# A change to a kernel

A Trainium2 kernel in Tile. Each change is traced through the code before it is run; then its result is given, and at the end why.

## The inputs

From the reference program:

~~~python
D_MODEL = 1024
BATCH = 1
SEQ = 2048
DEPTH = 1
DEC_BATCH = 8
DEC_SEQ = 4
PAST_LEN = 8192
PAGE_SIZE = 128
D_SSM = 512
SSM_GROUP = 16
N_GROUPS = D_SSM // SSM_GROUP
STATE_DIM = 64
N_HEADS = 8
N_KV = 2
HEAD_DIM = 64
Q_GROUP = N_HEADS // N_KV
D_ATTN = N_HEADS * HEAD_DIM
KV_DIM = N_KV * HEAD_DIM
WINDOW = 128
BLOCK = WINDOW
D_FF = 2816
CONV_W = 3
LN_EPS = 1e-5
ALPHA = (2 * DEPTH) ** 0.25
BETA = (8 * DEPTH) ** -0.25
D_IN = D_SSM + D_ATTN + 2 * KV_DIM + 2 * D_MODEL
SPLITS = [D_SSM, D_SSM + D_ATTN, D_SSM + D_ATTN + KV_DIM, D_SSM + D_ATTN + 2 * KV_DIM, D_SSM + D_ATTN + 2 * KV_DIM + D_MODEL]
kernel_name = 'hybrid_s5_swa_sink_convglu_deepnorm_step'
~~~

The reference program's inputs, by name, type and shape:

~~~text
x_prompt: float32 [1, 2048, 1024]
x_sample: float32 [8, 4, 1024]
cache_k_win: float32 [1, 8, 128, 2, 64]
cache_v_win: float32 [1, 8, 128, 2, 64]
state_ssm_re: float32 [1, 8, 32, 64]
state_ssm_im: float32 [1, 8, 32, 64]
state_ffn_conv: float32 [1, 8, 2, 2816]
w_in: float32 [1, 1024, 3328]
ssm_lam_re: float32 [1, 32, 64]
ssm_lam_im: float32 [1, 32, 64]
ssm_log_dt: float32 [1, 32]
ssm_b_re: float32 [1, 32, 64, 16]
ssm_b_im: float32 [1, 32, 64, 16]
ssm_c_re: float32 [1, 32, 16, 64]
ssm_c_im: float32 [1, 32, 16, 64]
ssm_d: float32 [1, 512]
w_glu: float32 [1, 512, 2048]
attn_sinks: float32 [1, 8]
w_attn_br: float32 [1, 512, 1024]
w_o: float32 [1, 1024, 1024]
ln1_g: float32 [1, 1024]
ln1_b: float32 [1, 1024]
w_up: float32 [1, 1024, 5632]
conv_w: float32 [1, 3, 2816]
conv_b: float32 [1, 2816]
w_down: float32 [1, 2816, 1024]
ln2_g: float32 [1, 1024]
ln2_b: float32 [1, 1024]
~~~

## The kernel

This version passes the check below. Parts that the changes do not touch are left out, as marked.

~~~python
import math
from contextlib import ExitStack
import concourse.bass as bass
import concourse.tile as tile
from concourse import mybir
from concourse._compat import with_exitstack
F32 = mybir.dt.float32
F32R = mybir.dt.float32r
I32 = mybir.dt.int32
AF = mybir.ActivationFunctionType
OP = mybir.AluOpType
PSUM = bass.MemoryType.PSUM
DRAM = bass.MemoryType.DRAM
DM, SEQ, TB = 1024, 2048, 512
NBLK = SEQ // TB
SPB = 1
DFF, NF = 2816, 22
NS = 32
# ... lines 19 to 35 stand in the diff
GELU_A = 0.044715
GELU_S = math.sqrt(2.0 / math.pi)
def fills(fn):
    fn.fills = True
    return fn
class Background:
    def __init__(self):
        self.now = 0
        self.todo = []
        self.n = 0
    def add(self, at, fn, order=0):
        self.todo.append((self.now + at, -order, self.n, getattr(fn, "fills", False), fn))
        self.n += 1
    def chain(self, at, stages, gap=1):
        for i, fn in enumerate(stages):
            for f in fn if isinstance(fn, tuple) else (fn,):
                if f is not None:
                    self.add(at + i * gap, f, i)
    def tick(self):
        due = sorted((x for x in self.todo if x[0] <= self.now), key=lambda x: (x[3], x[0], x[1], x[2]))
        self.todo = [x for x in self.todo if x[0] > self.now]
        self.now += 1
        for x in due:
            x[4]()
    def drain(self):
        while self.todo:
            self.tick()
@with_exitstack
def tile_hybrid_layer(ctx: ExitStack, tc: tile.TileContext,
                      x_prompt, x_sample, cache_k, cache_v, st_re, st_im, st_conv,
                      w_in, lam_re, lam_im, log_dt, b_re, b_im, c_re, c_im, d_skip,
                      w_glu, sinks, w_br, w_o, ln1_g, ln1_b, w_up, conv_w, conv_b, w_down, ln2_g, ln2_b,
                      y_p, y_s, kwin_p, vwin_p, kwin_s, vwin_s, re_p, im_p, re_s, im_s, conv_p, conv_s):
    nc = tc.nc
    V, A, G, T, SP = nc.vector, nc.scalar, nc.gpsimd, nc.tensor, nc.sync
    const = ctx.enter_context(tc.tile_pool(name="const", bufs=1))
    pool = ctx.enter_context(tc.tile_pool(name="act", bufs=1))
    wp = ctx.enter_context(tc.tile_pool(name="wts", bufs=1))
    small = ctx.enter_context(tc.tile_pool(name="small", bufs=1))
    psum = ctx.enter_context(tc.tile_pool(name="psum", bufs=1, space=PSUM))
    dram = ctx.enter_context(tc.tile_pool(name="dram", bufs=1, space=DRAM))
    ctx.enter_context(tc.manual_schedule())
    cnt = [0]
    def uid(s):
        cnt[0] += 1
        return f"{s}_{cnt[0]}"
    def S(name, cols=512, dt=F32):
        return pool.tile([128, cols], dt, name=uid(name), tag="s", bufs=SLOTS)
    def P(name="ps", shape=(128, 512)):
        return psum.tile(list(shape), F32, name=uid(name), tag="p", bufs=8)
    def sm(name, cols, bufs=8):
        return small.tile([128, cols], F32, name=uid(name), tag=f"sm{cols}", bufs=bufs)
    def act(out, in_, func=AF.Identity, scale=1.0, bias=0.0, **kw):
        if func is AF.Identity and not isinstance(bias, bass.AP) and bias == 0.0 and not isinstance(scale, bass.AP):
            A.activation(out, in_, AF.Copy, scale=scale, **kw)
        else:
            A.activation(out, in_, func, scale=scale, bias=bias, **kw)
    def stt(out, a, s, b, op0, op1, eng=V, **kw):
        eng.scalar_tensor_tensor(out, a, s, b, op0=op0, op1=op1, **kw)
    def tt(out, a, b, op, eng=V):
        eng.tensor_tensor(out, a, b, op=op)
    def ts(out, a, s1, s2=None, op0=OP.mult, op1=None, eng=V):
        if op1 is None:
            eng.tensor_scalar(out, a, s1, None, op0=op0)
        else:
            eng.tensor_scalar(out, a, s1, s2, op0=op0, op1=op1)
    def u_cols(w, r0, kk, c0, m):
        return lambda t: [(t.rearrange("p (k m) -> p k m", k=kk),
                           w[r0:r0 + 128 * kk, c0:c0 + m].rearrange("(k p) m -> p k m", p=128))]
    def unit_src(key):
        k = key[0]
        if k == "u":
            return u_cols(w_in, key[1] * 256, 2, 0, 512)
        if k == "k":
            return u_cols(w_in, 0, 8, 1024, 128)
        if k == "v":
            return u_cols(w_in, 0, 8, 1152, 128)
        if k == "q":
            return lambda t: [(t.rearrange("p (k h m) -> p k h m", k=8, h=2)[:, :, h, :],
                               w_in[:, 512 + h * 256 + key[1] * 64:512 + h * 256 + key[1] * 64 + 64]
                               .rearrange("(k p) m -> p k m", p=128)) for h in range(2)]
        if k == "gs":
            return u_cols(w_in, 0, 8, 1280 + key[1] * 128, 128)
        if k == "ga":
            return u_cols(w_in, 0, 8, 2304 + key[1] * 128, 128)
        if k == "glu":
            return lambda t: [(t.rearrange("p (k h m) -> p k h m", k=4, h=2)[:, :, h, :],
                               w_glu[:, h * DM + key[1] * 128:h * DM + key[1] * 128 + 128]
                               .rearrange("(k p) m -> p k m", p=128)) for h in range(2)]
        if k == "br":
            return lambda t: [(t[64 * h:64 * h + 64].rearrange("p (k m) -> p k m", k=4),
                               w_br[256 * h:256 * h + 256, key[1] * 256:key[1] * 256 + 256]
                               .rearrange("(k p) m -> p k m", p=64)) for h in range(2)]
        if k == "wo":
            return u_cols(w_o, key[2] * 256, 2, key[1] * 512, 512)
        if k == "ua":
            return u_cols(w_up, 0, 8, key[1] * 128, 128)
        if k == "ug":
            return u_cols(w_up, 0, 8, DFF + key[1] * 128, 128)
        if k == "dn":
            return u_cols(w_down, (GROUPS[key[1]][0] + 2 * key[3]) * 128, 2, key[2] * 512, 512)
        raise KeyError(key)
    order = []
    for b in range(NBLK):
        order += [("u", i) for i in range(4)] + [("k",), ("v",)]
# ... lines 141 to 149 stand in the diff
                order += [("ua", f), ("ug", f)]
            order += [("dn", g, h, i) for h in range(2) for i in range((f1 - f0) // 2)]
    class Weights:
        def __init__(self):
            self.raw, self.ready = {}, {}
            self.pos = self.dmas = self.splits = 0
        def load_to(self, n):
            while self.dmas < min(n, len(order)):
                t = wp.tile([128, 1024], F32, name=uid("wr"), tag="wr", bufs=3)
                for d, s in unit_src(order[self.dmas])(t):
                    SP.dma_start(d, s)
                self.raw[self.dmas] = t
                self.dmas += 1
        def split_to(self, n, eng=None):
            while self.splits < min(n, len(order)):
                t = self.raw.pop(self.splits)
                hi = wp.tile([128, 1024], F32R, name=uid("wh"), tag="wh", bufs=4)
                lo = wp.tile([128, 1024], F32R, name=uid("wl"), tag="wl", bufs=4)
                act(hi, t)
                e = eng or (G if self.splits % 3 == 2 and self.splits > 24 else V)
                tt(lo, t, hi.bitcast(F32), OP.subtract, eng=e)
                self.ready[self.splits] = (hi, lo)
                self.splits += 1
        def ahead(self):
            self.load_to(self.pos + 4)
            self.split_to(self.pos + 3)
        def order_key(self):
            return order[self.pos - 1] if self.pos else None
        def get(self, key, held=0):
            assert order[self.pos] == key, (order[self.pos], key)
            i = self.pos
            self.pos += 1
            self.load_to(i + 4)
            self.split_to(i + min(3, 4 - held))
            return self.ready.pop(i)
    W = Weights()
    bg = Background()
    def ws_unit(hi, lo, kk, xh, xl, cols, psl=None, late=False, part=(0, None)):
        psl = psl or [P() for _ in cols]
        ops = [(k, w, x) for k in range(kk) for w, x in ((hi, xh), (hi, xl), (lo, xh))]
        if late:
            ops = ([(k, hi, xh) for k in range(kk)] + [(k, lo, xh) for k in range(kk)]
                   + [(k, hi, xl) for k in range(kk)])
        for i, (k, w, x) in list(enumerate(ops))[part[0]:part[1]]:
            for ps, (c0, n) in zip(psl, cols):
                T.matmul(ps[:, :n], w[:, k, :], x[k][:, c0:c0 + n], start=(i == 0), stop=(i == len(ops) - 1))
        return psl
    def tok_mm(ps, ah, al, wh, wl, first, last, m):
        T.matmul(ps[:m], ah, wh, start=first, stop=False)
        T.matmul(ps[:m], ah, wl, start=False, stop=False)
        T.matmul(ps[:m], al, wh, start=False, stop=last)
    def sample_mm(ps, a, wh, wl, first, last):
# ... lines 202 to 206 left out
    def wide(n):
        t = [S("sp", 512, F32R) for _ in range((n + 7) // 8)]
# ... lines 209 to 247 left out
        ps = P()
# ... lines 249 to 256 left out
    for ct in range(4):
        for n in TABS:
            tabs[n, ct] = dram.tile([128, 512], F32, name=f"tab_{n}_{ct}")
# ... lines 260 to 266 left out
    def ssm_tables():
# ... lines 268 to 275 left out
        for r, src in enumerate((b_re, b_im)):
            SP.dma_start(bl4[:, r], src.rearrange("(a g) p c -> (g p) a c", g=2))
        cl = S("cl")
        for r, src in enumerate((c_re, c_im)):
# ... lines 280 to 432 left out
        def tile_steps(ct):
            A0, A1 = 4 * ct, 4 * ct + 4
# ... lines 435 to 438 left out
            def repeated(m, r, n):
                v = m[r][:, ct * 128:(ct + 1) * 128].rearrange("p (a c) -> p a c", c=16)
# ... lines 441 to 448 left out
            def into():
# ... lines 450 to 452 left out
                D.br = [S("brep"), S("brep")]
                for r in range(2):
                    act(xwv[r][:, :, 3, :], repeated(bm, r, 1)[:, :, 0, :])
                    act(D.br[r].rearrange("p (a s c) -> p a s c", s=4, c=16), repeated(bm, r, 4))
                cmul1(xwv[0][:, :, 0:3, :], xwv[1][:, :, 0:3, :], bm, pw3, 3,
                      D.s[:, 0:384].rearrange("p (a s c) -> p a s c", s=3, c=16))
            def out():
# ... lines 460 to 462 left out
                for r, nm in enumerate(("cr", "ci")):
                    made[nm, ct] = D.cw[r]
                    bg.add(2, lambda d=tabs[nm, ct], t=D.cw[r]: SP.dma_start(d, t))
            @fills
            def products():
                for r, nm in enumerate(("xr", "xi")):
# ... lines 469 to 473 left out
                    made[nm, ct] = o
                    bg.add(2, lambda d=tabs[nm, ct], t=o: SP.dma_start(d, t))
                D.ps = P()
                psv = D.ps.rearrange("p (a g t c) -> p a g t c", a=4, g=2, t=4)
                c0 = [c_[:, ct * 128:(ct + 1) * 128] for c_ in (cm[0], cneg)]
                for a in range(4):
                    for r in range(2):
                        T.matmul(psv[:, a, :, 0, :], D.br[r][:, a * 128:(a + 1) * 128], c0[r][:, a * 32:(a + 1) * 32],
                                 start=(r == 0), stop=(r == 1))
                    for r in range(2):
                        T.matmul(psv[:, a, :, 1:4, :], D.br[r][:, a * 128:(a + 1) * 128],
                                 D.cw[r].rearrange("p (a g t c) -> p a g t c", a=4, g=2, t=4)[:, a, :, 0:3, :],
                                 start=(r == 0), stop=(r == 1))
            def same():
# ... lines 488 to 497 left out
                made["tp", ct] = tp
                bg.add(2, lambda: SP.dma_start(tabs["tp", ct], tp))
                D.__dict__.clear()
            def phases():
# ... lines 502 to 514 left out
                made["er", ct], made["ei", ct] = er, ei
                bg.add(3, lambda: SP.dma_start(tabs["er", ct], er))
                bg.add(3, lambda: SP.dma_start(tabs["ei", ct], ei))
            return [into, out, products, same], phases
        steps = [(1, c_transposed)]
        gen = parameters()
        for i in range(5):
            steps.append((2 + i, lambda: next(gen, None)))
        steps.append((6, first_phases))
        for ct in range(4):
            fs, ph = tile_steps(ct)
            steps += [(CT0[ct] + i, f) for i, f in zip(TS, fs)]
            steps.append((CT0[ct] + TP, ph))
        return steps
# ... lines 529 to 531 left out
    def x_load(B, halves=(0, 1)):
# ... lines 533 to 538 left out
        if B.sp:
# ... lines 540 to 554 left out
        ps = P()
        for i in range(n):
            T.matmul(ps[:, 0:128], ident, mask[:, 0, :], start=True, stop=True)
    def x_split(B, k):
        if B.sp and k == 0:
            B.xs = wide(8)
        ps = P()
# ... lines 562 to 564 left out
        hi, lo = S("xh", 544, F32R), S("xl", 544, F32R)
        act(hi[:, 0:512], ps)
        tt(lo[:, 0:512], ps, hi[:, 0:512].bitcast(F32), OP.subtract)
        if B.sp:
            p2 = P()
            transpose_to(p2[:, 0:32], B.xin[4, h][0:32, c * 128:(c + 1) * 128], 32)
            act(hi[:, 512:544], p2[:, 0:32])
            act(B.xs[k][:, 0:32], p2[:, 0:32])
            tt(lo[:, 512:544], p2[:, 0:32], hi[:, 512:544].bitcast(F32), OP.subtract)
            tt(B.xs[k][:, 32:64], p2[:, 0:32], hi[:, 512:544].bitcast(F32), OP.subtract)
        B.xh[k], B.xl[k] = hi, lo
    def split(B, src, scale=None, name="z", own=None):
        n = 512 if own is not None else B.n
        hi, lo = S(name + "h", 544, F32R), S(name + "l", 544, F32R)
        if scale is None:
            act(hi[:, 0:n], src[:, 0:n])
            tt(lo[:, 0:n], src[:, 0:n], hi[:, 0:n].bitcast(F32), OP.subtract)
        else:
            act(hi[:, 0:n], src[:, 0:n], scale=scale)
            stt(lo[:, 0:n], src[:, 0:n], scale, hi[:, 0:n].bitcast(F32), OP.mult, OP.subtract)
# ... lines 585 to 588 left out
        return hi, lo
    def ssm_chain(B, ct):
        C = Blk()
        C.t = {}
        def load(names):
            for n in names:
                if B.b == 0:
                    C.t[n] = made.pop((n, ct))
                else:
                    C.t[n] = S("tb" + n)
                    SP.dma_start(C.t[n], tabs[n, ct])
        def load_in():
            load(("xr", "xi", "er", "ei"))
        def load_out():
            load(("cr", "ci", "tp"))
        @fills
        def s0():
            ps = P()
            for a in range(4):
                g = 8 * ct + 2 * a
                transpose_to(ps[:, a * 128:(a + 1) * 128], uT[:, g:g + 2].rearrange("p g s c -> p (g s c)"), 128)
            C.u = S("uP", 544)
            C.w = 136 if B.sp else 128
            C.uv = C.u[:, 0:4 * C.w].rearrange("p (a k) -> p a k", a=4)
            act(C.uv[:, :, 0:128], ps.rearrange("p (a k) -> p a k", a=4))
            if B.sp:
                ps = P()
                for a in range(4):
                    transpose_to(ps[:, a * 8:(a + 1) * 8], B.usT[ct][0:8, a * 128:(a + 1) * 128], 8)
                act(C.uv[:, :, 128:136], ps[:, 0:32].rearrange("p (a k) -> p a k", a=4))
        na = 1 if B.sp else 2
        @fills
        def s1():
            C.x = []
            for h in range(4 // na):
                ps = P()
                xv = ps[:, 0:2 * na * C.w].rearrange("p (a r k) -> p a r k", a=na, r=2)
                for a in range(na):
                    for r, n in enumerate(("xr", "xi")):
# ... lines 628 to 633 left out
        def s2():
            C.m = []
            if B.sp:
                C.xs = sm("xs", 64, 4)
                xs = C.xs.rearrange("p (r a k) -> p a r k", r=2, a=4)
            for h in range(2):
# ... lines 640 to 642 left out
                for i in range(0, 2, na):
# ... lines 644 to 646 left out
                    if B.sp:
# ... lines 648 to 651 left out
        def s3():
            for h in range(2):
                t1, t2, v1, v2 = C.m[h]
                for a in range(2):
                    gp = 4 * ct + 2 * h + a
# ... lines 657 to 659 left out
        def s4():
            C.h = []
            for h in range(2):
# ... lines 663 to 665 left out
                gp = 4 * ct + 2 * h
# ... lines 667 to 675 left out
        def s5():
# ... lines 677 to 684 left out
            C.y = ps
            if B.sp:
                ps = P()
                ops = ((lambda a: C.uv[:, a, 128:136], "tp"), (lambda a: B.h0[:, 0, 4 * ct + a, :], "cr"),
                       (lambda a: B.h0[:, 1, 4 * ct + a, :], "ci"))
                for i, (lhs, n) in enumerate(ops):
                    for a in range(4):
                        T.matmul(ps[32 * a:32 * a + 8, 0:128], lhs(a), C.t[n][:, a * 128:(a + 1) * 128],
                                 start=(i == 0), stop=(i == 2))
                C.ysp = ps
        def s6():
            C.yk = S("yk")
            act(C.yk.rearrange("p (t g c) -> p g t c", t=4, c=16), C.y.rearrange("p (g t c) -> p g t c", t=4, c=16))
            if B.sp:
                C.yks = S("yks")
                for a in range(4):
                    act(C.yks[0:8].rearrange("p (t a g c) -> p a g t c", t=4, a=4, g=2)[:, a],
                        C.ysp[32 * a:32 * a + 8, 0:128].rearrange("p (g t c) -> p g t c", t=4, c=16))
                sl = slice(4 * ct, 4 * ct + 4)
                h0, hn = B.h0, B.hn
                f = lambda r: a4[:, r, sl][:, :, None].to_broadcast([128, 4, 8])
                t1 = sm("hs", 32, 2)[:, :].rearrange("p (a b) -> p a b", a=4)
                for r in range(2):
                    xs = C.xs[:, r * 32:(r + 1) * 32].rearrange("p (a b) -> p a b", a=4)
                    tt(t1, h0[:, r, sl, :], f(0), OP.mult)
                    tt(hn[:, r, sl, :], t1, xs, OP.add)
                    tt(t1, h0[:, 1 - r, sl, :], f(1), OP.mult)
                    tt(hn[:, r, sl, :], hn[:, r, sl, :], t1, OP.add if r else OP.subtract)
        @fills
        def s7():
            ps = P()
            for t in range(4):
                transpose_to(ps[:, t * 128:(t + 1) * 128], C.yk[:, t * 128:(t + 1) * 128], 128)
            C.yt = ps
            if B.sp:
                ps = P()
                for t in range(4):
                    transpose_to(ps[:, t * 8:(t + 1) * 8], C.yks[0:8, t * 128:(t + 1) * 128], 8)
                C.yts = ps
        def s8():
            n = B.n
            y = S("y", 544)
            act(y[:, 0:512].rearrange("p (k t) -> p t k", t=4), C.yt.rearrange("p (t k) -> p t k", t=4))
            if B.sp:
                act(y[:, 512:544], C.yts[:, 0:32])
            q = S("yq", 544)
            act(q[:, 0:n], y[:, 0:n], AF.Square)
            stt(q[:, 0:n], q[:, 0:n], 1.0 / GELU_A, y[:, 0:n], OP.add, OP.mult)
            C.yy, C.q = y, q
        def s9():
            n, y, q = B.n, C.yy, C.q
            act(q[:, 0:n], q[:, 0:n], AF.Tanh, scale=GELU_S * GELU_A)
# ... lines 737 to 743 stand in the diff
        mk = mask[:, 2:4] if first else mask[:, 0:2]
        mk = mk.rearrange("p a k -> p (a k)")
        @fills
        def a0():
            C.s = [P(), P()]
            for j in range(4):
                o = C.s[j // 2][:, (j % 2) * 256:(j % 2) * 256 + 256]
                q = B.q[j][kv][:, qb * 128:(qb + 1) * 128]
                ks = slice(qb * 128, qb * 128 + 256)
                T.matmul(o, q, kh[kv][:, ks], start=True, stop=False)
                T.matmul(o, q, kl[kv][:, ks], start=False, stop=True)
        def a1():
            C.p = [S("pp"), S("pp")]
            C.nm = sm("nm", 4)
            for j in range(4):
                h = 4 * kv + j
                V.tensor_tensor_reduce(out=C.p[j // 2][:, (j % 2) * 256:(j % 2) * 256 + 256],
                                       in0=C.s[j // 2][:, (j % 2) * 256:(j % 2) * 256 + 256], in1=mk,
                                       scale=-0.125, scalar=nsk[:, h:h + 1], op0=OP.add, op1=OP.min,
                                       accum_out=C.nm[:, j:j + 1])
            C.es = sm("es", 4)
            tt(C.es, C.nm, sk[:, 4 * kv:4 * kv + 4], OP.add)
        def a2():
            C.sum = sm("su", 4)
            for j in range(4):
                o = C.p[j // 2][:, (j % 2) * 256:(j % 2) * 256 + 256]
                act(o, o, AF.Exp, scale=-1.0, bias=C.nm[:, j:j + 1], accum_out=C.sum[:, j:j + 1])
            act(C.es, C.es, AF.Exp)
            tt(C.sum, C.sum, C.es, OP.add)
            V.reciprocal(C.sum, C.sum)
        def a3():
            for j in range(4):
                o = C.p[j // 2][:, (j % 2) * 256:(j % 2) * 256 + 256]
                ts(o, o, C.sum[:, j:j + 1], eng=G)
        @fills
        def a4_():
            C.t = [P(), P()]
            for kt in range(2):
                for j in range(4):
                    o = (j % 2) * 256 + kt * 128
                    transpose_to(C.t[kt][:, j * 128:(j + 1) * 128], C.p[j // 2][:, o:o + 128], 128)
            B.pt[qb, kv] = [S("pt"), S("pt")]
            for kt in range(2):
                act(B.pt[qb, kv][kt], C.t[kt])
            C.__dict__.clear()
        @fills
        def a6():
            if kv == 1:
                B.ops[qb] = P()
                for h in range(2):
                    r = slice(64 * h, 64 * h + 64)
                    pt = B.pt.pop((qb, h))
# ... lines 796 to 809 left out
    def sample_consts(B):
        B.h0 = small.tile([128, 2, 16, 8], F32, name="h0", tag="h0", bufs=1)
        B.hn = small.tile([128, 2, 16, 8], F32, name="hn", tag="hn", bufs=1)
        hl_, sl = S("h0l"), S("sl")
        for r, src in enumerate((st_re, st_im)):
# ... lines 815 to 819 left out
        for i, (r0, n) in enumerate(parts):
# ... lines 821 to 831 left out
        B.ms = small.tile([128, 192], F32, name="msm", tag="msm", bufs=1)
# ... lines 833 to 837 left out
        B.srow = small.tile([128, 2, 2], F32, name="srow", tag="srow", bufs=1)
        B.qs = small.tile([128, 8, 4, 4], F32, name="qs", tag="qs", bufs=1)
        B.kvs = small.tile([128, 2, 32], F32, name="kvs", tag="kvs", bufs=1)
# ... lines 841 to 844 left out
        ps = P()
# ... lines 846 to 853 left out
        ps = P()
        for i, (r0, n) in enumerate(parts):
            transpose_to(ps[:, r0:r0 + n], cl[0:n, i * 128:(i + 1) * 128], n)
        act(csi.rearrange("p b j f -> p (b j f)"), ps[:, 0:352])
    def sample_chain(B):
# ... lines 859 to 872 left out
        def c1():
# ... lines 874 to 887 left out
            for i, dst in enumerate((kwin_s, vwin_s)):
# ... lines 889 to 892 left out
        def c2():
            st = [P(), P()]
            for b in range(8):
                for kv in range(2):
                    r = slice(64 * kv, 64 * kv + 64)
                    T.matmul(st[kv][:, b * 16:b * 16 + 16], C.kt[b // 4][r, (b % 4) * 128:(b % 4) * 128 + 128],
                             B.qs[r, b].rearrange("p j t -> p (j t)"), start=True, stop=True)
            for kv in range(2):
                r = slice(64 * kv, 64 * kv + 64)
                T.matmul(st[kv][0:32, 128:256], B.kvs[r, 0, :], B.qs[r].rearrange("p b j t -> p (b j t)"),
                         start=True, stop=True)
            C.a, C.b = S("sa"), S("sb")
            for kv in range(2):
                act(C.a[:, kv * 128:(kv + 1) * 128], st[kv][:, 0:128])
                act(C.b[0:32, kv * 128:(kv + 1) * 128], st[kv][0:32, 128:256])
        @fills
        def c4():
# ... lines 910 to 913 left out
            C.p = S("sp")
# ... lines 915 to 940 left out
        def c8():
# ... lines 942 to 957 left out
            for j in range(4):
                if j not in B.oh:
                    B.oh[j], B.ol[j] = S("oh", 544, F32R), S("ol", 544, F32R)
                hi = B.oh[j][:, 512:544].rearrange("p (t b) -> p t b", t=4)
                lo = B.ol[j][:, 512:544].rearrange("p (t b) -> p t b", t=4)
                act(hi, ov[:, j])
                tt(lo, ov[:, j], hi.bitcast(F32), OP.subtract)
            B.ready += 1
            C.__dict__.clear()
        return [c0, None, c1, c2, c4, c6, c8]
    def sample_state_out(B):
        for r, dst in enumerate((re_s, im_s)):
# ... lines 970 to 975 left out
    def ln_part(B, i, h):
        m = rows(B, i)
        if h == 0:
            B.st[i] = small.tile([128, 2, 6], F32, name=uid("st"), tag="st", bufs=6)
        V.bn_stats(B.st[i][:m, h, :], B.z[i][h][:m, 0:512])
    def ln_stats(B, i):
        m = rows(B, i)
        st = B.st.pop(i)
        mv = sm("mv", 2)
        rs = sm("rs", 2)
        V.bn_aggr(mv[:m], st[:m])
# ... lines 987 to 1024 left out
    def ln2_last(B, i):
        st, mv, rs, z = B.st.pop(i), sm("mv", 2), sm("rs", 2), B.z.pop(i)
        V.bn_aggr(mv, st)
# ... lines 1028 to 1034 left out
    def new_block(b):
        B = Blk()
        B.b, B.t0, B.sp, B.last = b, b * TB, b == SPB, b == NBLK - 1
        B.n = 544 if B.sp else 512
        B.ready = 0
        B.cols = [(0, 256), (256, 288)] if B.sp else [(0, 512)]
        B.nt = 5 if B.sp else 4
        B.xh, B.xl, B.gyh, B.gyl, B.oh, B.ol, B.ops, B.pt = {}, {}, {}, {}, {}, {}, {}, {}
        B.q, B.st, B.xin, B.xk = {}, {}, {}, {}
        return B
    def body(B, nxt):
        n, cols = B.n, B.cols
        segs = [(i, c0, min(c, 512 - c0)) for i, (c0, c) in enumerate(cols)]
        ups = [P() for _ in range(B.nt)]
        for i in range(4):
            hi, lo = (w.rearrange("p (k m) -> p k m", k=2) for w in W.get(("u", i), 0 if B.b else max(0, 3 - i)))
            for kk in range(2):
# ... lines 1052 to 1055 left out
                for s in range(4):
                    tok_mm(ups[s], B.xh[k][:, s:512:4], B.xl[k][:, s:512:4], hi[:, kk], lo[:, kk],
                           k == 0, k == 7, 128)
                if B.sp:
                    sample_mm(ups[4], B.xs[k], hi[:, kk], lo[:, kk], k == 0, k == 7)
            if i == 3:
                for s in range(4):
                    (act if s % 2 else V.tensor_copy)(uT[:, :, s, :], ups[s].rearrange("p (g c) -> p g c", c=16))
                if B.sp:
# ... lines 1065 to 1068 left out
                    B.usT = [S("usT") for ct in range(4)]
                    def spread():
                        for ct in range(4):
                            for s in range(4):
                                SP.dma_start(B.usT[ct][0:8].rearrange("p (g s c) -> p g s c", s=4, c=16)[:, :, s, :],
                                            us[8 * s:8 * s + 8, ct * 128:(ct + 1) * 128]
# ... lines 1075 to 1078 left out
        def full(key, kk=8):
            hi, lo = (w.rearrange("p (k m) -> p k m", k=kk) for w in W.get(key))
            ps = ws_unit(hi, lo, kk, B.xh, B.xl, cols)
# ... lines 1082 to 1086 left out
            V.tensor_copy(vt[:, 0, :], vt[:, 4, :])
        ps = full(("k",))
        for i, c0, c in segs:
            sl = slice(128 + c0, 128 + c0 + c)
            for h in range(2):
                for r in range(2):
                    act(kh[h][64 * r:64 * r + 64, sl], ps[i][64 * h:64 * h + 64, 0:c])
            for h in range(2):
                r = slice(64 * h, 64 * h + 64)
                for o in (r, slice(64 - 64 * h, 128 - 64 * h)):
                    tt(kl[h][o, sl], ps[i][r, 0:c], kh[h][r, sl].bitcast(F32), OP.subtract)
        if B.last:
            kx = S("kx")
            act(kx[:, 0:128], ps[0][:, 384:512])
        if B.sp:
            act(B.kvs[:, 0, :], ps[1][:, 256:288])
        bg.tick()
        ps = full(("v",))
        vr = S("vr", 544)
        for i, c0, c in segs:
            act(vr[:, c0:c0 + c], ps[i][:, 0:c])
        if B.sp:
            act(B.kvs[:, 1, :], ps[1][:, 256:288])
        @fills
        def value_rows():
            ps = P()
            for i in range(4):
                transpose_to(ps[:, i * 128:(i + 1) * 128], vr[:, i * 128:(i + 1) * 128], 128)
            act(vt[:, 1:5, :].rearrange("p a d -> p (a d)"), ps)
        bg.add(1, value_rows)
        bg.tick()
        def query(j):
            ps = full(("q", j))
            B.q[j] = [S("q", 512, F32R) for _ in range(2)]
            for i, c0, c in segs:
                for h in range(2):
                    r, o = (slice(64 * x, 64 * x + 64) for x in (h, 1 - h))
                    act(B.q[j][h][r, c0:c0 + c], ps[i][r, 0:c])
                for h in range(2):
                    r, o = (slice(64 * x, 64 * x + 64) for x in (h, 1 - h))
                    tt(B.q[j][h][o, c0:c0 + c], ps[i][r, 0:c], B.q[j][h][r, c0:c0 + c].bitcast(F32), OP.subtract)
            if B.sp:
                act(B.qs[:, :, j, :], ps[1][:, 256:288].rearrange("p (t b) -> p b t", t=4))
            bg.tick()
        if B.b:
            for j in range(4):
                query(j)
        if B.last:
            t = S("kwo")
            ps = P()
            transpose_to(ps[:, 0:128], kx[:, 0:128], 128)
            act(t[:, 0:128], ps[:, 0:128])
            G.dma_start(kwin_p.rearrange("w h d -> w (h d)"), t[:, 0:128])
# ... lines 1140 to 1146 stand in the diff
            bg.chain(SC, sample_chain(B))
        gs = []
        for j in range(8):
            if B.b == 0 and j == QP:
                for i in range(4):
                    query(i)
                attention(TA)
            ps = full(("gs", j))
            t = S("gs", 544)
            for p_, (c0, c) in zip(ps, cols):
                act(t[:, c0:c0 + c], p_[:, 0:c], AF.Tanh, scale=0.5)
            gs.append(t)
            bg.tick()
        ta = {}
        def gate_a(j):
            ps = full(("ga", j))
            t = S("ta", 544)
            for p_, (c0, c) in zip(ps, cols):
# ... lines 1165 to 1181 stand in the diff
                act(t[:, c0:c0 + c], b_[:, 0:c], AF.Tanh, scale=0.5)
                stt(t[:, c0:c0 + c], t[:, c0:c0 + c], 1.0, a_[:, 0:c], OP.add, OP.mult)
            stt(gs[j][:, 0:n], gs[j][:, 0:n], 1.0, t[:, 0:n], OP.add, OP.mult)
            bg.tick()
        B.gyh.clear()
        B.gyl.clear()
        if B.sp:
            sample_state_out(B)
        B.z = {}
# ... lines 1191 to 1199 stand in the diff
                j = 2 * jj + h
                ps = ws_unit(hi[:, :, h], lo[:, :, h], 4, B.oh, B.ol, cols)
                if h:
                    W.ahead()
                t = ta.pop(j)
                for p_, (c0, c) in zip(ps, cols):
                    stt(t[:, c0:c0 + c], t[:, c0:c0 + c], 1.0, p_[:, 0:c], OP.add, OP.mult)
                stt(t[:, 0:n], gs[j][:, 0:n], 0.5, t[:, 0:n], OP.mult, OP.add)
                mh[j], ml[j] = split(B, t, 0.5, "mg", ms[j])
                gs[j] = None
            bg.tick()
            if jj == 2:
                for i in range(B.nt):
                    z = [S("xr"), S("xr")]
                    for h in range(2):
                        sl = slice(h * 512, (h + 1) * 512)
                        if i < 4:
                            SP.dma_start(z[h], x_prompt[B.t0 + i * 128:B.t0 + (i + 1) * 128, sl])
                        else:
# ... lines 1219 to 1226 stand in the diff
        bg.drain()
        def wo_mm(ps, i, hi, lo, k0):
            m = rows(B, i)
            c0 = i * 128
            for kk in range(2):
                k = k0 + kk
                if i == 4:
                    sample_mm(ps, ms[k], hi[:, kk], lo[:, kk], k == 0, k == 7)
                else:
                    tok_mm(ps, mh[k][:, c0:c0 + m], ml[k][:, c0:c0 + m], hi[:, kk], lo[:, kk], k == 0, k == 7, m)
        def lower_rows(z, ps, m):
            if m == 32:
                tt(z[:32, 0:512], z[:32, 0:512], ps[32:64], OP.add)
        def wo_evict(ps, i, h):
            m = rows(B, i)
            z = B.z[i][h]
            stt(z[:m, 0:512], z[:m, 0:512], ALPHA, ps[:m], OP.mult, OP.add)
            lower_rows(z, ps, m)
            ln_part(B, i, h)
        g1t, b1t = bcast(ln1_g, "g1t"), bcast(ln1_b, "b1t")
        acc = [P() for _ in range(B.nt)]
        for i in range(4):
            hi, lo = (w.rearrange("p (k m) -> p k m", k=2) for w in W.get(("wo", 0, i)))
            for t in range(B.nt):
                wo_mm(acc[t], t, hi, lo, 2 * i)
            bg.tick()
        W.load_to(W.pos + 4)
        W.split_to(W.pos + 3)
        for t in range(B.nt):
            if t == 4:
                W.split_to(W.pos + 4)
            wo_evict(acc[t], t, 0)
        acc = {}
        four = [[w.rearrange("p (k m) -> p k m", k=2) for w in W.get(("wo", 1, i), i)] for i in range(4)]
        x1h = {k: S("x1h", 544, F32R) for k in range(8)}
        x1l = {k: S("x1l", 544, F32R) for k in range(8)}
        tps = {}
        scales = {}
        def ln_scale(i):
            scales[i] = ln_stats(B, i)
        def ln1(i):
            m = rows(B, i)
            rs = scales.pop(i)
            z = B.z[i]
            act(z[1][:m, 0:512], z[1][:m, 0:512], AF.Identity, scale=rs[:m, 0:1], bias=rs[:m, 1:2])
            ts(z[0][:m, 0:512], z[0][:m, 0:512], rs[:m, 0:1], rs[:m, 1:2], op0=OP.mult, op1=OP.add)
        def x1_transpose(i):
            m = rows(B, i)
            for k in range(8):
                src = B.z[i][k // 4][:m, (k % 4) * 128:(k % 4) * 128 + 128]
                if i == 4:
                    if k == 0:
# ... lines 1279 to 1291 left out
        def x1_evict(half):
# ... lines 1293 to 1298 left out
            f = [S("x1f") for _ in range(4)]
# ... lines 1300 to 1324 left out
        for t in ([0, 4, 1] if B.sp else [0, 1]):
# ... lines 1326 to 1331 left out
        if B.sp:
# ... lines 1333 to 1350 left out
        if B.sp:
            for fn in x1_evict(2):
                fn()
# ... lines 1354 to 1358 left out
        def ffn_tail(f, pa, meanwhile):
            ae = S("ae", 544)
            G.tensor_copy(ae[:, 0:2], cc[:, :, f])
            for i, c0, c in segs:
                act(ae[:, 2 + c0:2 + c0 + c], pa[i][:, 0:c])
# ... lines 1364 to 1369 left out
            if B.sp:
# ... lines 1371 to 1373 left out
                act(ex[:, 16:48], pa[1][:, 256:288])
# ... lines 1375 to 1386 left out
        def ffn_gate(f, pg, meanwhile):
            c_ = fst.c
            for p_, (c0, c) in zip(pg, cols):
# ... lines 1390 to 1393 left out
        def first_units():
            units = [(n_, f) for f in range(2) for n_ in ("ua", "ug")]
            w = [[x.rearrange("p (k m) -> p k m", k=8) for x in W.get(key, i)] for i, key in enumerate(units)]
            if B.sp:
                halves = cols
# ... lines 1399 to 1405 left out
            def half0(i, late=False, part=(0, None)):
                if not B.sp and v0[i] is None:
                    pv_[i] = [P()]
                    v0[i], v1[i] = pv_[i][0][:, 0:256], pv_[i][0][:, 256:512]
                ws_unit(*w[i], 8, x1h, x1l, halves[0:1], v0[i:i + 1], late=late, part=part)
            def half1(i, late=False):
                if B.sp:
                    v1[i] = P()
                    pv_[i] = [v0[i], v1[i]]
                ws_unit(*w[i], 8, x1h, x1l, halves[1:2], v1[i:i + 1], late=late)
# ... lines 1416 to 1422 left out
            for i in (2, 3):
                if i == FU:
                    x1_transpose(2)
                    x1_transpose(3)
                    for fn in x1_evict(1):
                        fn()
# ... lines 1429 to 1436 left out
        for g, (f0, f1) in enumerate(GROUPS):
            if B.sp:
                hs.update(zip(range(f0, f1), wide(f1 - f0)))
            if g == 1 and nxt is not None and nxt.sp:
                steps = sample_consts(nxt)
                for at in (1, 6, 9):
                    bg.add(at, lambda: next(steps, None))
            if g == 0:
                first_units()
            for f in range(f0 or 2, f1):
                wa = [w.rearrange("p (k m) -> p k m", k=8) for w in W.get(("ua", f))]
                pa = ws_unit(*wa, 8, x1h, x1l, cols)
                ffn_tail(f, pa, W.ahead)
                bg.tick()
                wg = [w.rearrange("p (k m) -> p k m", k=8) for w in W.get(("ug", f))]
                pg = ws_unit(*wg, 8, x1h, x1l, cols)
                hh[f], hl[f] = ffn_gate(f, pg, W.ahead)
                bg.tick()
            if g == 1:
                x1h.clear()
                x1l.clear()
# ... lines 1458 to 1499 left out
                if outer:
                    four = [get(nu - 4 + i, i) for i in range(4)]
                    for t in range(B.nt):
                        for i in range(4):
                            dn_mm(t, nu - 4 + i, four[i])
                        dn_evict(t)
                        ln2_last(B, t)
                    del four
            hh.clear()
            hl.clear()
            hs.clear()
        if nxt is not None:
            nxt.tb = bg.now
        if not B.last:
            for t in range(B.nt):
                n0, n1, n2 = ln2_chain(B, t)
                bg.add(0, n0)
                bg.add(t, n1)
                bg.add(t + 1, n2)
    def last_states():
        ps = P()
        for r in range(2):
            transpose_to(ps[0:16, r * 128:(r + 1) * 128], hc[:, r, :], 128)
        t = S("hco")
        act(t[0:16, 0:256], ps[0:16, 0:256])
        for r, dst in enumerate((re_p, im_p)):
            G.dma_start(dst.rearrange("(a g) p -> a (g p)", g=2), t[0:16, r * 128:(r + 1) * 128])
        ps = P()
        transpose_to(ps[0:44, 0:128], cc.rearrange("p j f -> p (j f)"), 128)
        t = S("cco")
        act(t[0:44, 0:128], ps[0:44, 0:128])
        G.dma_start(conv_p.rearrange("j (f p) -> (j f) p", p=128), t[0:44, 0:128])
        co = conv_s.rearrange("b j (f p) -> (b j f) p", p=128)
        cs2 = cso.rearrange("p b j f -> p (b j f)")
        for r0, m in ((0, 128), (128, 128), (256, 96)):
            ps = P()
            transpose_to(ps[0:m, 0:128], cs2[:, r0:r0 + m], 128)
            t = S("cso")
            act(t[0:m, 0:128], ps[0:m, 0:128])
            G.dma_start(co[r0:r0 + m], t[0:m, 0:128])
    B = new_block(0)
    x_quarter(B, 0)
    W.load_to(1)
    x_quarter(B, 1)
    W.load_to(2)
    x_load(B, (1,))
    W.load_to(3)
    vector_loads()
    x_split(B, 0)
    x_split(B, 1)
    warm_up(10)
    for at, step in ssm_tables():
        bg.add(at, step)
# ... lines 1553 to 1564 stand in the diff
    bg.drain()
_INS = ['x_prompt', 'x_sample', 'cache_k_win', 'cache_v_win', 'state_ssm_re', 'state_ssm_im', 'state_ffn_conv',
        'w_in', 'ssm_lam_re', 'ssm_lam_im', 'ssm_log_dt', 'ssm_b_re', 'ssm_b_im', 'ssm_c_re', 'ssm_c_im', 'ssm_d',
        'w_glu', 'attn_sinks', 'w_attn_br', 'w_o', 'ln1_g', 'ln1_b', 'w_up', 'conv_w', 'conv_b', 'w_down',
        'ln2_g', 'ln2_b']
_OUTS = [(1, 2048, 1024), (8, 4, 1024), (1, 1, 128, 2, 64), (1, 1, 128, 2, 64), (1, 8, 128, 2, 64),
         (1, 8, 128, 2, 64), (1, 1, 32, 64), (1, 1, 32, 64), (1, 8, 32, 64), (1, 8, 32, 64),
         (1, 1, 2, 2816), (1, 8, 2, 2816)]
def build(nc):
    aps = {}
    shapes = {'x_prompt': (1, 2048, 1024), 'x_sample': (8, 4, 1024), 'cache_k_win': (1, 8, 128, 2, 64),
              'cache_v_win': (1, 8, 128, 2, 64), 'state_ssm_re': (1, 8, 32, 64), 'state_ssm_im': (1, 8, 32, 64),
              'state_ffn_conv': (1, 8, 2, 2816), 'w_in': (1, 1024, 3328), 'ssm_lam_re': (1, 32, 64),
              'ssm_lam_im': (1, 32, 64), 'ssm_log_dt': (1, 32), 'ssm_b_re': (1, 32, 64, 16),
              'ssm_b_im': (1, 32, 64, 16), 'ssm_c_re': (1, 32, 16, 64), 'ssm_c_im': (1, 32, 16, 64),
              'ssm_d': (1, 512), 'w_glu': (1, 512, 2048), 'attn_sinks': (1, 8), 'w_attn_br': (1, 512, 1024),
              'w_o': (1, 1024, 1024), 'ln1_g': (1, 1024), 'ln1_b': (1, 1024), 'w_up': (1, 1024, 5632),
              'conv_w': (1, 3, 2816), 'conv_b': (1, 2816), 'w_down': (1, 2816, 1024), 'ln2_g': (1, 1024),
              'ln2_b': (1, 1024)}
    args = []
    for name in _INS:
        ap = nc.dram_tensor(f"in_{name}", shapes[name], F32, kind="ExternalInput").ap()
        args.append(ap if name == 'x_sample' else ap[0])
    for i, shape in enumerate(_OUTS):
        ap = nc.dram_tensor(f"out_{i}", shape, F32, kind="ExternalOutput").ap()
        for _ in range({0: 1, 1: 0, 2: 2, 3: 2, 6: 2, 7: 2, 10: 2}.get(i, 1)):
            ap = ap[0]
        args.append(ap)
    with tile.TileContext(nc) as tc:
        tile_hybrid_layer(tc, *args)
def kernel(**inputs):
# ... lines 1596 to 1602 stand in the diff
    return tuple(r.results[0][f"out_{i}"] for i in range(len(_OUTS)))
~~~

## The check

Each version is built for the chip and then run in the instruction-level simulator with its race detector on. The run must end, and the outputs must be finite and agree with the reference within bounds. A version can fail by a data race, a semaphore race, a deadlock, NaN or inf, wrong values, a read of memory that it has not written, or a refusal by the build. The simulator fills memory that was never written with NaN and refuses most reads of bytes that still belong to an earlier tile. Tile gives a tile its slot at its first write; tiles of one tag take their slots in the order in which the code first writes them, while other ready work may be reordered; a deadlock over slots is found when the kernel is built.

## Change 1, to the kernel above

~~~diff
--- before.py
+++ after.py
@@ -19,17 +19,17 @@
 WIN = 128
 NEG = -1.0e30
 ALPHA = 2.0 ** 0.25
-SLOTS = 61
+SLOTS = 66
 FU = 2
 GROUPS = ((0, 12), (12, 22))
 CT0 = (7, 9, 10, 11)
 TS, TP, TC = (0, 1, 3, 4), 3, 4
 TA = 1
-ST = (2, 3, 5, 6)
-ST1 = (2, 3, 5, 6)
+ST = (2, 5, 8, 11)
 AT = 1
-AT1 = 1
-AS = 7
+AT1 = 6
+AS = 9
+AS1 = 7
 AS0 = 5
 SC = 9
 QP = 8
@@ -141,9 +141,7 @@
         gq = [("gs", j) for j in range(8)]
         at = 0 if b else QP
         order += gq[:at] + [("q", j) for j in range(4)] + gq[at:]
-        order += [("ga", j) for j in range(8) if b == 0] + [("glu", j) for j in range(8)]
-        for jj in range(4):
-            order += [("ga", j) for j in (2 * jj, 2 * jj + 1) if b] + [("br", jj)]
+        order += [("ga", j) for j in range(8)] + [("glu", j) for j in range(8)] + [("br", jj) for jj in range(4)]
         order += [("wo", h, i) for h in range(2) for i in range(4)]
         for g, (f0, f1) in enumerate(GROUPS):
             for f in range(f0, f1):
@@ -737,7 +735,9 @@
             stt(y[:, 0:n], q[:, 0:n], 1.0, y[:, 0:n], OP.add, OP.mult)
             B.gyh[ct], B.gyl[ct] = split(B, y, 0.5, "gy")
             C.__dict__.clear()
-        return [load_in, None, s0, s1, s2, (load_out, s3), s4, s5, s6, s7, s8, s9]
+        if B.b == 0:
+            return [load_in, load_out], [s0, s1, s2, s3, s4, None, s5, s6, s7, s8, s9]
+        return [], [load_in, None, s0, None, s1, s2, (load_out, s3), s4, None, s5, s6, s7, s8, s9]
     def attn_chain(B, qb, kv):
         C = Blk()
         first = B.b == 0 and qb == 0
@@ -1140,7 +1140,7 @@
             G.dma_start(vwin_p.rearrange("w h d -> w (h d)"), vt[:, 4, :])
         def attention(at):
             for i in range(8):
-                bg.chain(at + ((AS if B.b else AS0) * i) // 5, attn_chain(B, i // 2, i % 2))
+                bg.chain(at + ((AS1 if B.sp else AS if B.b else AS0) * i) // 5, attn_chain(B, i // 2, i % 2))
         if B.b:
             attention(AT1 if B.sp else AT)
         if B.sp:
@@ -1165,17 +1165,20 @@
                 act(t[:, c0:c0 + c], p_[:, 0:c], AF.Tanh, scale=0.5)
             ta[j] = t
             bg.tick()
-        if B.b == 0:
-            if QP == 8:
-                for i in range(4):
-                    query(i)
-                attention(TA)
-            for j in range(8):
-                gate_a(j)
+        if B.b == 0 and QP == 8:
+            for i in range(4):
+                query(i)
+            attention(TA)
+        for j in range(8):
+            gate_a(j)
+        B.xh.clear()
+        B.xl.clear()
         for j in range(8):
             hi, lo = (w.rearrange("p (k h m) -> p k h m", k=4, h=2) for w in W.get(("glu", j)))
-            pa = ws_unit(hi[:, :, 0], lo[:, :, 0], 4, B.gyh, B.gyl, cols)
-            pb = ws_unit(hi[:, :, 1], lo[:, :, 1], 4, B.gyh, B.gyl, cols)
+            pa, pb = ([P() for _ in cols] for _ in range(2))
+            for part in ((0, 9), (9, 12)) if j == 0 else ((0, 12),):
+                for h, ps in enumerate((pa, pb)):
+                    ws_unit(hi[:, :, h], lo[:, :, h], 4, B.gyh, B.gyl, cols, ps, part=part)
             W.ahead()
             t = S("tb", 544)
             for a_, b_, (c0, c) in zip(pa, pb, cols):
@@ -1191,9 +1194,6 @@
         mh, ml = {}, {}
         ms = wide(8) if B.sp else [None] * 8
         for jj in range(4):
-            for j in (2 * jj, 2 * jj + 1):
-                if j not in ta:
-                    gate_a(j)
             assert B.ready == B.nt
             hi, lo = (w.rearrange("p (k h m) -> p k h m", k=4, h=2) for w in W.get(("br", jj)))
             for h in range(2):
@@ -1219,8 +1219,6 @@
                             for t in range(4):
                                 SP.dma_start(z[h][8 * t:8 * t + 8], x_sample[:, t, sl])
                     B.z[i] = z
-        B.xh.clear()
-        B.xl.clear()
         B.oh.clear()
         B.ol.clear()
         B.q.clear()
@@ -1553,12 +1551,11 @@
     for b in range(NBLK):
         nxt = new_block(b + 1) if b + 1 < NBLK else None
         for ct in range(4):
-            st = ssm_chain(B, ct)
-            if b:
-                bg.chain((ST1 if B.sp else ST)[ct], st)
-            else:
-                bg.add(CT0[ct] + TC, st[0])
-                bg.chain(CT0[ct] + TC, st[2:])
+            tables, steps = ssm_chain(B, ct)
+            at = ST[ct] if b else CT0[ct] + TC
+            for fn in tables:
+                bg.add(at, fn)
+            bg.chain(at, steps)
         body(B, nxt)
         if nxt is not None:
             B = nxt
@@ -1596,7 +1593,7 @@
     import numpy as np
     import concourse.bacc as bacc
     from concourse.bass_utils import run_bass_kernel_spmd
-    nc = bacc.Bacc("TRN2", target_bir_lowering=False, num_devices=1)
+    nc = bacc.Bacc("TRN2", target_bir_lowering=False, num_devices=1, dynamic_dma_scratch_size=4096)
     build(nc)
     arrays = {f"in_{name}": np.ascontiguousarray(inputs[name]) for name in _INS}
     r = run_bass_kernel_spmd(nc, [arrays], core_ids=[0])
~~~

### Trace

1. Hunks in order.
   - Constants: `SLOTS` goes from 61 to 66 (SBUF tag "s"). `ST` is respaced, `ST1` goes, `AT1` is 6, `AS` is 9, and `AS1 = 7` is new.
   - `order`: all eight "ga" units come before "glu" in every block, and "br" comes last.
   - `ssm_chain` returns two lists and has more `None` gaps.
   - `attention` picks `AS1` for the sample block.
   - `body`: `gate_a` runs for all blocks before glu, the `xh`/`xl` clear moves up, and glu j=0 is issued in parts (0,9) and (9,12).
   - The driver is rewritten for the two lists.
   - `Bacc` gets `dynamic_dma_scratch_size=4096`.

2. Weight order: does every `W.get` match `order`? For block 0, `order` gives u, k, v, gs×8, q×4, ga×8, glu×8, br×4. The body's gs loop never meets `j == QP` because QP is 8; then come four `query`, eight `gate_a`, glu and br. For b≥1 it is q×4, gs×8, ga×8, glu×8, br×4, and the body matches. The assertion in `get` holds.

3. Space. A tag slot is sized to its largest tile, 544×4 = 2176 bytes. Five more slots add 10880 bytes per partition. The scratch was 16 KiB by the Trainium skill's SBUF page; 4096 frees 12288 bytes. The total falls by 1408, so it fits if the baseline fitted. Whether 4 KiB suffices for the descriptors of the `G.dma_start` calls: the visible ones move up to 128 rows in one contiguous run each, about nine descriptors per engine and side by the skill's DMA page. The page gives no minimum scratch size. No printed DMA looks large.

4. Is `B.gyh[3]` filled before glu j=0 reads it? The tick of the "u" loop is in left-out lines. The old block b≥1 had its last chain start at 6 with 12 entries, so `s9` fell at 17 and needed 18 ticks. It had k 1, v 1, q 4, gs 8 = 14, so the u loop must give at least 4. New b≥1: start 11, 14 entries, `s9` at 24, which needs 25 ticks. Available: 4+1+1+4+8+8 = 26. Enough.

5. Block 0: `at = CT0[3] + TC` = 15, eleven entries, `s9` at 25, which needs 26 ticks. Available: 4+1+1+8+4+8 = 26. Exactly enough, with u ticks per block as in step 4. `ssm_tables` and the chains are added at `now` = 0.

6. Block 0's early `load_out`: is `made["tp", ct]` present? `same` is scheduled at CT0+TS[3] = CT0+4, and `load_out` at CT0+TC = CT0+4, the same tick. The sort key is (fills, time, -order, n). Neither has `@fills`, both were added with order 0, and `same` was added first, in the `ssm_tables()` loop. So `same` runs before `load_out`. "cr" and "ci" come from `out` at CT0+1. `load_in` finds xr (CT0+3) and er (CT0+3). No missing key.

7. `s0` of ct 0 in blocks b≥1 stays at 2+2 = 4, after the fourth u tick, so `uT` and `usT` are read no earlier than before. The other tiles come later, and `uT` is rewritten only in the next block's u phase. Last `s0`: 11+2 = 13.

8. `B.ready == B.nt` at br. In the old blocks attention i=7 began at 1+9 = 10 and had gs 8 + glu 8 + ga 2 = 18 ticks, so the attention chain has at most 8 entries. New sample block: 6 + 49//5 = 15, last entry at most 22; ticks gs 8 + ga 8 + glu 8 = 24. New plain blocks: 1 + 63//5 = 13, last at most 20. Sample chain: 9+6 = 15. Block 0 is unchanged: 8+7 = 15 of 16 ticks. The assertion holds.

9. Glu j=0 in parts. Ops 0 to 8 are k = 0..2 into pa, then pb; ops 9 to 11 are k = 3. `start=(i == 0)` and `stop` use the index in the full list, so start is issued once per tile. Two groups are open together, and the PSUM page warns that a second first-matmul clears a shared bank's bits. Each `P()` is 512 fp32, a whole bank, and live tiles never share one. Accumulation is intact.

10. Moved clear of `xh`/`xl`: every `full` caller (k, v, q, gs, ga) precedes it; glu reads `gyh`, br reads `oh`. Nothing reads an emptied dictionary.

11. PSUM slots, eight. In the sample block `s1` holds 4 at ticks 6, 9, 12, 15; `s5` 2 at 11, 14, 17, 20; `s7` 2 at 13, 16, 19, 22: no two coincide. Attention's `a0` holds 2 at 16, 17, 18, 20, 21, 23, 24, 25. The visible SSM and attention holds peak near five, and `full` takes two. Consumers run before fills. At 23 and 24 the sample chain's hidden `c4`/`c6` holds join, which cannot be counted. Earlier they stood beside glu, which needs four banks where `full` needs two, so a deadlock is not indicated.

12. SBUF "s" slots, live in program order, now that xh/xl stay beside eight `ta`. Plain block, tick 24: xh/xl 16, gs 8, ta 7, gy 8, oh/ol 8 = 47. Assuming the order a0, a1, a2, a3, a4_, a6 without gaps, attention starts 18, 20, 21, 23 leave pt 2, p+pt 4, p 2, p 2 = 10. Total 57 of 66. Sample block at 24: the same 47 and q 8, plus pt of start 18, p and pt of start 20, p of 21 and of 23 = 65, leaving one for what the sample chain still holds between `c6` and `c8`. That part is left out. At tick 25, xh/xl have had their last reader. This is the tightest place, and no printed line shows it exceeded.

13. Small tags: `sm("xs", 64, 4)` lives from s2 at +5 to s6 at +10 with starts 3 apart, so two live of four. `hn` is read by `sample_state_out` after glu, past `s6` at 21. Fine.

14. Weighing. No fault is shown. The riskiest new access is block 0's early `load_out`, closed by the `n` tie-break in `tick`. The main remaining risk is slot pressure in the sample block, a deadlock at build; a lesser one is the smaller DMA scratch. The forecast is a pass.

Verdict before the run: it passes the check (chance of passing: 73 in 100).

### Result

The version passed the check. It also gave the right result on a Trainium2 chip.

## Why change 1 passed

A near version deadlocked:

~~~text
DeadlockException: Deadlock detected!
Tile ps_1165_7181 (needed by I-7183, InstMatmult from kernel.py::191) is waiting for a slot of tag 'p' of pool 'psum' (bufs=8); all of that tag's slots are held by ps_1157_7133, ps_1158_7146, ps_1159_7159, ps_1160_7162, ps_1161_7165, ps_1162_7168, ps_1163_7171, ps_1164_7172.
If the tiles on a line above must be live at the same time, raise bufs= for their tag or give some of them another tag.
  line 1595, in kernel: build(nc)
  line 1588, in build: with tile.TileContext(nc) as tc:
~~~

From that version to this one:

~~~diff
--- before.py
+++ after.py
@@ -20,5 +20,5 @@
 NEG = -1.0e30
 ALPHA = 2.0 ** 0.25
-SLOTS = 61
+SLOTS = 66
 FU = 2
 GROUPS = ((0, 12), (12, 22))
@@ -26,7 +26,9 @@
 TS, TP, TC = (0, 1, 3, 4), 3, 4
 TA = 1
-ST = (2, 5, 7, 10)
+ST = (2, 5, 8, 11)
 AT = 1
+AT1 = 6
 AS = 9
+AS1 = 7
 AS0 = 5
 SC = 9
@@ -1139,7 +1141,7 @@
         def attention(at):
             for i in range(8):
-                bg.chain(at + ((AS if B.b else AS0) * i) // 5, attn_chain(B, i // 2, i % 2))
+                bg.chain(at + ((AS1 if B.sp else AS if B.b else AS0) * i) // 5, attn_chain(B, i // 2, i % 2))
         if B.b:
-            attention(AT)
+            attention(AT1 if B.sp else AT)
         if B.sp:
             bg.chain(SC, sample_chain(B))
@@ -1170,4 +1172,6 @@
         for j in range(8):
             gate_a(j)
+        B.xh.clear()
+        B.xl.clear()
         for j in range(8):
             hi, lo = (w.rearrange("p (k h m) -> p k h m", k=4, h=2) for w in W.get(("glu", j)))
@@ -1216,6 +1220,4 @@
                                 SP.dma_start(z[h][8 * t:8 * t + 8], x_sample[:, t, sl])
                     B.z[i] = z
-        B.xh.clear()
-        B.xl.clear()
         B.oh.clear()
         B.ol.clear()
@@ -1592,5 +1594,5 @@
     import concourse.bacc as bacc
     from concourse.bass_utils import run_bass_kernel_spmd
-    nc = bacc.Bacc("TRN2", target_bir_lowering=False, num_devices=1)
+    nc = bacc.Bacc("TRN2", target_bir_lowering=False, num_devices=1, dynamic_dma_scratch_size=4096)
     build(nc)
     arrays = {f"in_{name}": np.ascontiguousarray(inputs[name]) for name in _INS}
~~~

The place most likely to break is the eight-slot PSUM tag `p` in the sample block. There `na` is 1, so `s1` takes four banks; `s5` takes two there. Each set waits for its reader in the next tick (`s2`, `s6`).

The near version had `ST = (2, 5, 7, 10)`. `s1` of tile 2 fell at 7+4 = 11 and `s5` of tile 0 at 2+9 = 11. `attention(AT)`, called after ten ticks, put the first `a0` at 11 too: 2+4+2 = 8 banks. The ids match: `ps_1157_7133` and `ps_1158_7146` lie 13 apart (`s5`: one tile, twelve matmuls), `ps_1159_7159` to `ps_1162_7168` lie 3 apart (`s1`), and `ps_1163_7171`, `ps_1164_7172` are adjacent (`a0`). The next `full` then asked for `ps_1165_7181`, ahead of every reader.

With `ST = (2, 5, 8, 11)`, `s1` runs at 6, 9, 12, 15 and `s5` at 11, 14, 17, 20, so they never meet. `attention(AT1 if B.sp else AT)` starts `a0` at 16, after the last `s1`. The rule, tiles held past the tag's `bufs` before their readers, comes from the code and the message. Either edit alone is not run.

The trace in hindsight. Step 11 decided it: its tick lists for `s1`, `s5`, `s7` and `a0` recount correctly, including the ten ticks before `attention` is called, and the banks printed there leave room for `full`.



Step 3 guessed that a 4096-byte scratch suffices, step 4 inferred the u ticks, whose lines are left out, from the old schedule, step 11 could not count `c4` and `c6`, and step 12 assumed the order of the attention stages and could not see part of the sample chain. The pass settles that the slots and the scratch are enough for this kernel, and the chip run agrees. Step 14 named the early `load_out` as the riskiest new access, and slot pressure in the sample block as the main remaining risk; the near run broke in that second place, on the PSUM banks.

To carry over. When chains of staged work are respaced, list for every tick the PSUM tiles held until a later tick, in the block where each stage takes most, and add what the main stream asks for next, against the tag's `bufs`.
